# A change to a kernel

A Trainium2 kernel in raw Bass. Each change is traced through the code before it is run; then its result is given, and at the end why.

## The inputs

From the reference program:

~~~python
D_MODEL = 1024
BATCH = 1
SEQ = 256
DEPTH = 2
N_CONV_LAYERS = DEPTH // 2
N_ATTN_LAYERS = DEPTH - N_CONV_LAYERS
N_HEADS = 8
HEAD_DIM = D_MODEL // (2 * N_HEADS)
V_HEAD_DIM = 2 * HEAD_DIM
CONV_WIDTH = 31
FFN_CONV_WIDTH = 3
D_FF = ((8 * D_MODEL // 3 + 255) // 256) * 256
N_BUCKETS = 32
MAX_DISTANCE = 128
MAX_EXACT = N_BUCKETS // 2
Q_BLOCK = 128
EPS = 1e-6
N_MIXERS = 2
CHUNK = 64
RMS_EPS = 1e-6
RWKV_HEAD = 64
RWKV_HEADS = D_MODEL // RWKV_HEAD
DECAY_LORA = max(32, int(round(1.8 * D_MODEL ** 0.5 / 32)) * 32)
A_LORA = max(32, int(round(1.8 * D_MODEL ** 0.5 / 32)) * 32)
GATE_LORA = max(32, int(round(0.6 * D_MODEL ** 0.8 / 32)) * 32)
GN_EPS = 64e-5
N_SHIFT_MIX = 6
SGU_BLOCK = 128
D_SGU = D_MODEL
SGU_GROUPS = 8
SGU_GROUP_DIM = D_SGU // SGU_GROUPS
LN_EPS = 1e-5
D_FF_2 = -(-8 * D_MODEL // (3 * 256)) * 256
N_A = (DEPTH + 1) // N_MIXERS + (0 if N_MIXERS == 2 else 0)
N_B = DEPTH // N_MIXERS
_drawn_inputs = setup_inputs
def setup_inputs(seed=0):
    out = dict(first_inputs(seed))
    for name, value in second_inputs(seed + 1).items():
        if name != "x":
            out[name + "_2"] = value
    return out
def setup_inputs(seed=0):
    import zlib
    import numpy as np
    out = dict(_drawn_inputs(seed))
    spreads = {}
    factors = {'cm_b1': 2.966, 'rwkv_gn_b_2': 3.584, 'sgu_b_in_2': 4.847, 'sgu_ln_b_2': 8.0}
    for name, (base, spread) in spreads.items():
        noise = np.random.default_rng([zlib.crc32(name.encode()), seed]).standard_normal(out[name].shape)
        drawn = base * np.exp(spread * noise) if base else spread * noise
        out[name] = __import__('jax').numpy.asarray(drawn.astype(out[name].dtype))
    for name, factor in factors.items():
        out[name] = (out[name] * factor).astype(out[name].dtype)
    return out
~~~

## The kernel

This version passes the check below. Parts that the changes do not touch are left out, as marked.

~~~python
from contextlib import ExitStack
import math
import numpy as np
import concourse.bass as bass
from concourse import mybir
F32 = mybir.dt.float32
F32R = mybir.dt.float32r
ALU = mybir.AluOpType
ACT = mybir.ActivationFunctionType
AX_X = mybir.AxisListType.X
ds = bass.ds
P = 128
D = 1024
T = 256
DC = D // P
DFF = 2816
FC = DFF // P
# ... lines 18 to 21 left out
HEADS = 8
HEAD_DIM = 64
# ... lines 24 to 28 left out
RH = 16
RN = 64
LORA = 64
# ... lines 32 to 34 left out
KT, KT_DOWN = DC, FC // 2
# ... lines 36 to 91 left out
COL = {}
# ... lines 93 to 99 left out
CCOL = {}
_at = 0
for _n, _c in CONSTS:
    CCOL[_n] = _at
    _at += _c
NCONST = _at
TABLES = [("of_taps", 2 * TURNS), ("to_waves", 2 * TURNS), ("from_waves", WT * T)]
for _n, _c in TABLES:
    CCOL[_n] = _at
# ... lines 109 to 111 left out
def constants():
# ... lines 113 to 123 left out
    bucket = np.where(n < 16, n, np.minimum(large, 31)).astype(int)
# ... lines 125 to 145 left out
def program(nc, w8, w11, wmod, par, con, xin, relb, crow, lora_in, lora_out, sgu_ws, sgu_bs, out):
    scratch = nc.dram_tensor("rel_bias_rows", (HEADS, 384), F32, kind="Internal").ap()
    with ExitStack() as ctx:
        used = {}
        def S(name):
            if name not in used:
                used[name] = ctx.enter_context(nc.semaphore(name))
            return used[name]
# ... lines 154 to 167 left out
        X = fixed("X", [P, DC, T])
        par_sb = fixed("par_sb", [P, NPAR])
        con_sb = fixed("con_sb", [P, NCONST])
        root_at = top[0]
        root = fixed("root", [P, 2, T])
        inv = fixed("inv", [P, 2, T])
# ... lines 174 to 193 left out
        OH = at(2, "OH", [P, DC, T], F32R)
# ... lines 195 to 230 left out
        bias = at(11, "bias", [P, HEADS, T], F32R)
# ... lines 232 to 244 left out
        xs = at(9, "xs", [P, DC, T]), at(7, "xs_a", [P, DC, T]), at(8, "xs_g", [P, DC, T])
        l1 = at(10, "l1", [P, DC, 2 * LORA + 2 * P])
        l2 = at(12, "l2", [P, 3, D])
# ... lines 248 to 250 left out
        W_ = at(9, "W_", [P, DC, T])
        A_ = at(7, "A_", [P, DC, T])
        G_ = at(10, "G_", [P, DC, T])
# ... lines 254 to 265 left out
        BLK, NB, MAT = 32, 4, 2 * RH
# ... lines 267 to 273 left out
        VR = nc.alloc_sbuf_tensor_at("VR", [P, 2, D], F32, offset=hi_at)
# ... lines 275 to 294 left out
        ps01, ps23, ps45 = (ctx.enter_context(nc.psum_tensor(n, [P, 1024], F32)) for n in ("ps01", "ps23", "ps45"))
        PS = [x[:, 512 * n:512 * (n + 1)] for x in (ps01, ps23, ps45) for n in range(2)]
# ... lines 297 to 300 left out
        def col(name, n=0):
            return par_sb[:, COL[name] + n:COL[name] + n + 1]
        def cols(name, n, m):
            return par_sb[:, COL[name] + n:COL[name] + n + m]
        def const(name, width=P):
            return con_sb[:, CCOL[name]:CCOL[name] + width]
# ... lines 307 to 312 stand in the diff
        mm_done, evac_done = S("mm_done"), S("evac_done")
        mod_done = S("mod_done")
        par_landed, con_landed, x_landed = S("par_landed"), S("con_landed"), S("x_landed")
        operand_ready = S("operand_ready")
        ready_at, n = {}, 0
        for name in ("conv_up", "conv_down", "ffn0_up", "att_k", "att_q", "att_out", "ffn1_up", "rw_k", "rw_r",
# ... lines 319 to 323 left out
        for k, name in enumerate(("ffn0_down", "ffn1_down", "glu0_down", "glu1_down")):
# ... lines 325 to 356 left out
        FIRST_HEADS, OWN_STEPS = 5, 13
        SPREAD_BANK = 2, 7, 6, 2, 7, 4, 5, 3
        def weighed_at(m):
            return PS[7 if m < OWN_STEPS else 4 + m % 2][:, (m % 2) * P:(m % 2 + 1) * P]
        def head_sums(first, end):
            return PS[7 if end <= FIRST_HEADS else 3][:, T + 4 * first:T + 4 * end]
# ... lines 363 to 368 stand in the diff
                return
            eng.wait_ge(sem, value)
        def bodies(eng, name, body, peel_first=False, peel_last=False, peel_all=False):
            n = COUNT[name] // SLOTS
            if peel_all:
                for i in range(n):
                    body(i, i == n - 1)
                return
            a, b = int(peel_first), n - int(peel_last)
# ... lines 378 to 394 left out
            def add(self, ins):
                ins.then_inc(self.sem, 1)
                self.n += 1
# ... lines 398 to 403 left out
        def _(sp):
            sp.dma_start(cond[0:1], crow).then_inc(S("c_landed"), 16)
            def load_mod(m, s):
                wait(sp, mod_done, slot_free(m, s) if isinstance(m, int) else m)
# ... lines 408 to 412 left out
            def load_unit(name, i, r):
                kt = TILES[name]
                src = w8 if kt == KT else w11
                wait(sp, lo_made, START[name] - 3 + r + 4 * i)
# ... lines 417 to 428 left out
            def lora_weights():
                sp.wait_ge(evac_done, START["rw_k"])
                sp.dma_start(l1[:], lora_in.rearrange("p (c n) -> p c n", c=DC)).then_inc(S("late_landed"), 16)
                sp.dma_start(l2[:], lora_out.rearrange("p (c n) -> p c n", c=3)).then_inc(S("late_landed"), 16)
# ... lines 433 to 439 left out
            for m in range(MOD_START):
                load_mod(m, SLOT_OF[m])
                if m == 1:
                    sp.dma_start(con_sb[:, 0:EARLY], con[:, 0:EARLY]).then_inc(con_landed, 16)
# ... lines 444 to 446 left out
                if m == 9:
                    sp.dma_start(of_taps[:].rearrange("p a f -> p (a f)"),
                                 con[:, CCOL["of_taps"]:CCOL["of_taps"] + 2 * TURNS]).then_inc(S("filter_table"), 16)
# ... lines 450 to 452 left out
            def body(name, i):
                for r in range(SLOTS):
# ... lines 455 to 463 left out
                    if name == "conv_up" and isinstance(i, int) and i == 0 and r == SLOTS - 1:
                        sp.dma_start(tables[:], con[:, CCOL["to_waves"]:NTABLES]).then_inc(S("late_landed"), 16)
# ... lines 466 to 468 left out
            for name in NAMES:
                if name == "conv_down":
                    sp.dma_start(con_sb[:, EARLY:NCONST], con[:, EARLY:NCONST]).then_inc(S("late_landed"), 16)
# ... lines 472 to 484 left out
        def _(pe):
# ... lines 486 to 495 left out
            def to_waves(c):
                pe.wait_ge(S("dft_lo"), u_lo(c))
                wait(pe, S("spectrum_made"), c)
# ... lines 499 to 510 left out
            def from_waves(c):
                pe.wait_ge(S("dft_lo"), p_lo(c))
                wait(pe, S("cv_ready"), c)
# ... lines 514 to 530 left out
            def filter_waves():
# ... lines 532 to 540 left out
                for c in range(DC):
                    wait(pe, S("dft_hi"), c if c >= 2 else 0)
# ... lines 543 to 547 left out
            def two_units(name, oh, ol, fresh, after_chunk, beside):
                start = START[name]
                for r in range(2):
                    pe.wait_ge(lo_made, start + r + 1)
                    if not fresh:
                        wait(pe, evac_done, start + r - 3)
# ... lines 554 to 568 left out
            def layer(name, oh, ol, between=None, peel_first=False, fresh=False, after_chunk=None, beside=0, amid=None,
                      peel_all=False, together=False):
                kt, start = TILES[name], START[name]
                down = kt == KT_DOWN
                def body(i, last):
                    both = together and isinstance(i, int) and i == 0
                    if both:
                        two_units(name, oh, ol, fresh, after_chunk, beside)
                        for r in range(2):
                            if between and start:
                                between(i, r)
                    for r in range(2 if both else 0, SLOTS):
                        u = start + 4 * i + r
                        k0 = kt * (r % 2) if down else 0
                        bank = PS[r - r % 2 if down else r]
                        pe.wait_ge(lo_made, u + 1)
                        if not (fresh and isinstance(i, int) and i == 0):
                            wait(pe, evac_done, u - 3)
                        elif r == 0:
                            pe.wait_ge(evac_done, start)
                        for k in range(kt):
                            if r == 0 or (down and r == 1):
                                pe.wait_ge(S("hidden_split") if down else operand_ready, ready_at[name] + k0 + k + 1)
                            w = slice(k * P, (k + 1) * P)
                            first = k == 0 and (not down or r % 2 == 0)
                            final = k == kt - 1 and (not down or r % 2 == 1)
                            pe.matmul(bank[:, 0:T], lo[:, r, w], oh[:, k0 + k], start=first, stop=False)
                            pe.matmul(bank[:, 0:T], hi[:, r, w], ol[:, k0 + k], start=False, stop=False)
                            ins = pe.matmul(bank[:, 0:T], hi[:, r, w], oh[:, k0 + k], start=False, stop=final)
                            if amid and k == kt // 2 - 1:
                                amid(i, r)
                            if after_chunk and isinstance(i, int) and i == 0 and r < 3:
                                after_chunk(r, k)
                            if beside and isinstance(i, int) and i == 0 and r == 0 and k < kt - 1:
                                keep_busy(1, 7, beside)
                        ins.then_inc(mm_done, 1)
                        if between:
                            between(i, r)
                bodies(pe, name, body, peel_first=together or peel_first, peel_all=peel_all)
# ... lines 608 to 611 left out
            def spread_inverse(key, x):
                pe.wait_ge(S("inverse_made"), INVERSES[key])
                for h in range(2):
                    ins = pe.matmul(SPREAD[:, x * T + h * P:x * T + (h + 1) * P], tok[:, x, 2 + h:3 + h].to_broadcast([P, P]),
                                    ident, start=True, stop=True)
# ... lines 617 to 715 left out
            def scores(n):
# ... lines 717 to 720 left out
                wait(pe, S("att_exp"), 2 * n - 2)
# ... lines 722 to 724 left out
                for c in range(2):
                    rows = slice(HEAD_DIM * c, HEAD_DIM * (c + 1))
# ... lines 727 to 729 left out
            def turn_probs(m):
                pe.wait_ge(S("att_probs"), m + 1)
                wait(pe, S("aT_copied"), m)
# ... lines 733 to 740 left out
            def weigh_values(m):
                pe.wait_ge(S("v_copied"), 2 * (m // 2) + 2)
                pe.wait_ge(S("aT_copied"), m + 1)
                wait(pe, S("o_copied"), m)
# ... lines 745 to 764 left out
            def attend(s):
                if s % 2 == 0 and s >= 6:
                    wait(pe, S("o_copied"), s - 3)
# ... lines 768 to 779 left out
            for u in range(DC):
# ... lines 781 to 783 left out
                wait(pe, S("v_copied"), 2 * u - 2)
# ... lines 785 to 836 left out
            def kk_sum(c):
                pe.wait_ge(S("kksq_ready"), c + 1)
                half_sums(PS[4][0:RH, 0:T], (root, inv)[c % 2][:, 0], c).then_inc(S("kk_summed"), 1)
# ... lines 840 to 842 left out
            layer("rw_k", OH, OL, kk_sums, beside=P, together=True)
# ... lines 844 to 846 left out
            for k in range(DC):
                for j in range(2):
                    pe.wait_ge(S("xs_ready"), DC * j + k + 1)
                    ins = pe.matmul(PS[j][LORA * j:LORA * (j + 1), 0:T], l1[:, k, LORA * j:LORA * (j + 1)], xs[j][:, k],
                                    start=(k == 0), stop=(k == DC - 1))
                    if k == DC - 1:
# ... lines 853 to 885 stand in the diff
                for odd in range(2):
                    wait(pe, S("dg_made"), 4 * half_of + 2 * odd)
                    for q in range(4):
                        for j in range(NB):
                            for tb, b in ((0, 2 * half_of + odd), (1, 2 * half_of + 1 - odd)):
                                rows, c, blk = rows_of(b), 4 * half_of + q, slice(BLK * j, BLK * (j + 1))
                                ins = pe.matmul(PS[4 + tb][blk, (4 * b + q) * BLK:(4 * b + q + 1) * BLK],
                                                Bt_[rows, c, tb * P + BLK * j:tb * P + BLK * (j + 1)],
                                                AR[rows, c, tb, 0, blk], start=True, stop=True)
                                if (q, j) == (3, NB - 1):
                                    ins.then_inc(S("dg_made"), 1)
            def decayed_products(tb, g):
                wait(pe, S("at_copied"), 4 * tb + g)
# ... lines 899 to 925 left out
            for g in range(8):
                wait(pe, S("rwt_copied"), g - 3)
# ... lines 928 to 933 left out
            def gram(tb, g, qs, even_k, odd_k, even_b, odd_b):
                to = (g, even_k, even_b), (g + 1, odd_k, odd_b)
                for q in qs:
                    n = q - qs[0]
                    for b, pk, pb in to:
                        rows, tok, c = rows_of(b), slice(tb * P, (tb + 1) * P), 4 * (b // 2) + q
                        pe.matmul(PS[pk[n // 2]][:, (n % 2) * T:(n % 2 + 1) * T], Kt_[rows, c, tok],
                                  AR[rows, c, tb].rearrange("p a t -> p (a t)"), start=True, stop=True)
                    for b, pk, pb in to:
                        rows, tok, c = rows_of(b), slice(tb * P, (tb + 1) * P), 4 * (b // 2) + q
# ... lines 944 to 999 left out
            def z_part(k):
# ... lines 1001 to 1004 left out
                for b in (g, g + 1):
                    for q in range(4):
                        v = VR[:, tb, head(b, q) * RN:(head(b, q) + 1) * RN]
                        dst = bank_of(k)[:, (4 * (b % 2) + q) * RN:(4 * (b % 2) + q + 1) * RN]
# ... lines 1009 to 1110 left out
            for c in range(DC):
                wait(pe, S("gn_scaled"), c // 2 - 2)
# ... lines 1113 to 1143 left out
            def spatial(g):
                wait(pe, S("sgu_used"), g - 3)
# ... lines 1146 to 1157 left out
        def _(act):
            def weights_hi(name, i, r, kt):
                u = START[name] + 4 * i + r + LEAD
                s = (r + LEAD) % SLOTS
                act.wait_ge(raw_landed[s], 16 * (START[name] // 4 + (r + LEAD) // SLOTS + 1) + 16 * i)
                wait(act, mm_done, u - 3)
                act.activation(hi[:, s, 0:kt * P], raw[:, s, 0:kt * P], ACT.Copy).then_inc(hi_made, 1)
# ... lines 1165 to 1167 left out
            def layer(name, evacuate, peel_first=False, hold=False, peel_all=False, made=0, third=False):
                start, kt, nxt = START[name], TILES[name], next_tiles(name)
                def body(i, last):
                    for r in range(SLOTS):
                        if isinstance(i, int) and i == 0 and r < made:
                            pass
                        elif not (last and r >= LEAD):
                            weights_hi(name, i, r, kt)
                        elif nxt and not hold:
                            weights_hi(name, i, r, nxt)
                        if third and last and r == SLOTS - 1:
                            weights_hi(name, i, SLOTS, nxt)
                        evacuate(i, r, start + 4 * i + r)
                bodies(act, name, body, peel_first=peel_first or start == 0 or made > 0, peel_last=(nxt != kt or start == 0 or third),
                       peel_all=peel_all)
            def copy_out(dst, func=ACT.Copy, b=None, scale=1.0):
                def evacuate(i, r, u):
                    act.wait_ge(mm_done, u + 1)
                    c = 4 * i + r
                    o = dst[:].rearrange("p c t -> p (c t)")[:, ds(T * c, T)]
                    if b is None:
                        ins = act.activation(o, PS[r][:, 0:T], func, scale=scale)
                    else:
                        ins = act.activation(o, PS[r][:, 0:T], func, bias=par_sb[:, ds(COL[b[0]] + b[1] + c, 1)])
                    ins.then_inc(evac_done, 1)
# ... lines 1193 to 1199 stand in the diff
                    if down and r % 2 == 0:
                        return
                    act.wait_ge(mm_done, u + 1)
                    c = 2 * i + r // 2 if down else 4 * i + r
                    src = PS[r - 1 if down else r][:, 0:T]
                    if biased:
                        act.activation(flatSQ[:, ds(T * c, T)], src, ACT.Square, bias=par_sb[:, ds(COL["cm_b2"] + c, 1)]
                                       ).then_inc(S("ysq_ready"), 1)
                        act.activation(flatY[:, ds(T * c, T)], src, ACT.Identity, scale=gain(c), bias=bgain[:, ds(c, 1)]
                                       ).then_inc(evac_done, 1)
                    else:
                        act.activation(flatSQ[:, ds(T * c, T)], src, ACT.Square).then_inc(S("ysq_ready"), 1)
                        act.activation(flatY[:, ds(T * c, T)], src, ACT.Copy, scale=gain(c)
# ... lines 1213 to 1218 left out
            def take_root(dst, sums, mean, e, summed, count, done):
                act.wait_ge(summed, count)
                act.activation(dst, sums, ACT.Sqrt, scale=mean, bias=e).then_inc(done, 1)
            def scaled_hi(n, gain):
                for c in range(0, DC, 2):
                    for k in (c, c + 1):
                        wait_x(act, n - 1, k)
                        act.activation(OH[:, k], X[:, k], ACT.Copy, scale=gain(k)).then_inc(S("oh_ready"), 1)
# ... lines 1227 to 1253 left out
            def conv_ffn_up(name, l):
                def evacuate(i, r, u):
# ... lines 1256 to 1260 left out
                    wait(act, S("prod_made"), pair - 1)
                    act.activation(tmp[:, kind, q], PS[r][:, 0:T], ACT.Identity, scale=flatpar[:, ds(w, 1)],
                                   bias=flatpar[:, ds(b, 1)]).then_inc(S("tap2_made"), 1)
# ... lines 1264 to 1286 left out
            act.activation(tapsT[0:TAPS].rearrange("p c n -> p (c n)"), ps01[0:TAPS], ACT.Copy).then_inc(S("dft_hi"), 1)
            act.preload_act_table(ACT.Sigmoid)
            for c in range(DC):
                act.wait_ge(S("dft_summed"), SUMMED["filter", c])
                both = (ps01 if c % 2 else ps23)[:].rearrange("p (a n) -> p a n", a=2)[:, :, 0:TURNS]
                act.activation(filters[:, c], both, ACT.Copy).then_inc(S("dft_hi"), 1)
                if c in (1, 2):
                    act.wait_ge(raw_landed[c - 1], 16)
                    act.activation(hi[:, c - 1, 0:KT * P], raw[:, c - 1, 0:KT * P], ACT.Copy).then_inc(hi_made, 1)
            norm(0, [(OH, 0, 0)])
            def gated_hi(c):
# ... lines 1298 to 1300 left out
                act.activation(utH[:, c % 2].rearrange("p h n -> p (h n)"), PS[4][:, 0:T], ACT.Copy).then_inc(S("dft_hi"), 1)
# ... lines 1302 to 1307 left out
            def conv_out(c):
                act.wait_ge(S("dft_summed"), SUMMED["from", c])
                act.activation(cv[:, c], PS[7][:, 0:T], ACT.Identity, bias=col("cm_dwb", c)).then_inc(S("cv_ready"), 1)
            def conv_up(i, r, u):
# ... lines 1312 to 1319 left out
                wait(act, evac_done, START["conv_up"] + 4 * i + r - 3)
                act.activation(tmp[:, 0, r // 2], PS[r][:, 0:T], ACT.Sigmoid,
                               bias=par_sb[:, ds(COL["cm_b1"] + DC + c, 1)]).then_inc(S("glu_gate"), 1)
                if c == 0:
                    act.wait_ge(S("late_landed"), 32)
                    act.activation(dH[:].rearrange("p h f -> p (h f)"), tables[:, 0:2 * TURNS], ACT.Copy).then_inc(S("dft_hi"), 1)
                if c == 1:
                    act.activation(cH[:].rearrange("p k t -> p (k t)"), tables[:, 2 * TURNS:], ACT.Copy).then_inc(S("dft_hi"), 1)
# ... lines 1328 to 1341 left out
            for c in range(DC + 1):
                if c < DC:
                    act.wait_ge(S("cv_scaled"), c + 1)
                    act.activation(Y[:, c], cv[:, c], ACT.Silu, bias=col("cm_ln_b", c)).then_inc(S("cv_silu"), 1)
                if c:
                    act.wait_ge(S("cv_silu"), c)
                    act.activation(OH[:, c - 1], Y[:, c - 1], ACT.Copy).then_inc(S("oh_ready"), 1)
# ... lines 1349 to 1357 left out
            def query_hi(c):
                act.wait_ge(S("ht_ready"), 2 * DC + c + 1)
                act.activation(PH[:, c], HT[:, c], ACT.Identity, bias=mods[:, 48 + c:49 + c]).then_inc(S("oh_ready"), 1)
# ... lines 1361 to 1371 left out
            def queries_and_biases(i, r, u):
                queries_out(i, r, u)
                if 4 * i + r == 1:
                    act.wait_ge(S("lam_sum"), 1)
                    act.activation(small[:, 4:6], PS[7][:, 0:2], ACT.Exp).then_inc(S("lam_exp"), 1)
                if 4 * i + r == 2:
                    act.wait_ge(S("bias_landed"), 16)
                    act.wait_ge(operand_ready, ready_at["att_q"] + DC)
                    act.activation(identR[:], ident, ACT.Copy).then_inc(S("bias_hi"), 1)
                    act.activation(bias[:], biasrev[:, :, ::-1], ACT.Copy, scale=-1.0).then_inc(S("bias_hi"), 1)
            layer("att_q", queries_and_biases, peel_all=True)
            NA = 2 * HEADS
            def exponents(n):
# ... lines 1385 to 1387 left out
                wait(act, S("att_probs"), n - 1)
                for c in range(2):
                    act.activation(pr[:, s, c, 0:nk], banks[c][:, T - nk:T], ACT.Exp, scale=-1.0,
                                   bias=small[:, 8 + 2 * s + c:9 + 2 * s + c],
                                   accum_out=small[:, 12 + 2 * s + c:13 + 2 * s + c]).then_inc(S("att_exp"), 1)
            def turned_probs(m):
                nk = P * (m % 2 + 1)
                act.wait_ge(S("aT_done"), m + 1)
                wait(act, S("pv_done"), m - 3)
                act.activation(aT[:, m % 4, 0:nk], PS[6][:, (m % 2) * P:(m % 2) * P + nk], ACT.Copy).then_inc(S("aT_copied"), 1)
            def head_out(m):
# ... lines 1399 to 1402 left out
                if m % 2:
                    act.wait_ge(S("o_copied"), m + 1)
                    wait(act, S("ostat_done"), h - 1)
# ... lines 1406 to 1410 left out
            def head_hi(c):
                act.wait_ge(S("o_normed"), c + 1)
                act.activation(OH[:, c], O[:, c], ACT.Copy).then_inc(S("oh_ready"), 1)
# ... lines 1414 to 1442 left out
            def mixed_hi(n, dst, chunks):
                for c in chunks:
                    act.wait_ge(S("xt_ready"), DC * n + c + 1)
                    act.activation(dst[:, c], xt[:, c % 4], ACT.Copy).then_inc(S("xh_ready"), 1)
            mixed_hi(0, OH, range(DC))
            def keys_out(i, r, u):
                k = 4 * i + r
                act.wait_ge(mm_done, u + 1)
                wait(act, S("kk_summed"), k - 1)
                act.activation((root, inv)[k % 2][:, 0], PS[r][:, 0:T], ACT.Square, scale=col("k_k", k)
                               ).then_inc(S("kksq_ready"), 1)
                act.activation(K_[:, k], PS[r][:, 0:T], ACT.Copy).then_inc(evac_done, 1)
# ... lines 1455 to 1484 stand in the diff
                    for g in (2 * k, 2 * k + 1):
                        act.wait_ge(S("cum_ready"), g + 1)
                        act.activation(E1[:, 4 * g:4 * g + 4], cum[:, 4 * g:4 * g + 4], ACT.Exp, scale=-KAPPA
                                       ).then_inc(S("e1_ready"), 1)
                        act.wait_ge(S("e1_ready"), g + 1)
                        act.activation(E2[:, 4 * g:4 * g + 4], cum[:, 4 * g:4 * g + 4], ACT.Exp, scale=KAPPA
                                       ).then_inc(S("e2_ready"), 1)
                copy_out(R_)(i, r, u)
                if k in (5, 6):
                    act.wait_ge(S("abt_made"), 2 * (k - 4))
# ... lines 1495 to 1501 stand in the diff
                act.wait_ge(S("at_done"), n + 1)
                act.activation(flat(AT[:, 4 * n:4 * n + 4]), PS[6 + n % 2][:, :], ACT.Copy).then_inc(S("at_copied"), 1)
            def values_out(i, r, u):
                k = 4 * i + r
                if k == 0:
                    act.wait_ge(S("k_scaled"), 4)
# ... lines 1508 to 1511 left out
            layer("rw_v", values_out, peel_first=True, hold=True)
            for g in range(8):
                act.wait_ge(S("rwt_done"), g + 1)
                dst = (VR if g < 4 else Btok)[:, (g % 4) // 2, (g % 2) * 512:(g % 2 + 1) * 512]
                act.activation(dst, PS[g % 4][:, :], ACT.Copy).then_inc(S("rwt_copied"), 1)
            def blocks_of(bank, rows, width):
                return bank[rows, :].rearrange("p (n w) -> p n w", w=width)
            def place_diagonal(b):
                rows = slice(BLK * b, BLK * (b + 1))
                act.activation(TT[rows, :, rows], TTd[rows], ACT.Copy).then_inc(S("diag_placed"), 1)
            act.wait_ge(S("tm_made"), 1)
            act.activation(Tm[BLK:2 * BLK, :, BLK:], Tm[BLK:2 * BLK, :, 0:BLK], ACT.Copy).then_inc(S("level_by_act"), 1)
# ... lines 1524 to 1558 left out
            def y_copy(k):
                tb, g = PAIRS[k]
                act.wait_ge(S("yc_done"), k + 1)
                act.activation(Yc[:, 2 * g:2 * g + 4, tb * P:(tb + 1) * P],
                               bank_of(k)[:, :].rearrange("p (q t) -> p q t", q=4), ACT.Copy).then_inc(S("yc_copied"), 1)
# ... lines 1564 to 1568 left out
            for c in range(4):
                act.activation(G2[:, c], G_[:, c], ACT.Copy, scale=col("gn_w", c)).then_inc(S("g_scaled"), 1)
            z_copy(2)
            for c in range(4, DC):
                act.activation(G2[:, c], G_[:, c], ACT.Copy, scale=col("gn_w", c)).then_inc(S("g_scaled"), 1)
# ... lines 1574 to 1591 left out
            for p in range(DC // 2):
                act.wait_ge(S("yg_ready"), p + 1)
                act.activation(OH[:, 2 * p:2 * p + 2], Yc[:, 2 * p:2 * p + 2], ACT.Copy).then_inc(S("oh_ready"), 2)
# ... lines 1595 to 1615 left out
            def gate_norm(i, r, u):
# ... lines 1617 to 1624 left out
                if k in (4, 5):
                    for c in range(4 * (k - 4), 4 * (k - 4) + 4):
                        act.wait_ge(S("v_scaled"), c + 1)
                        act.activation(Vs_[:, c], Vs_[:, c], ACT.Identity, bias=col("sgu_ln_b", c)).then_inc(S("vn_ready"), 1)
                if k == 6:
                    for g in range(4):
                        act.wait_ge(S("turned"), g + 3)
                        act.activation(VNT[:, g // 2, 4 * (g % 2):4 * (g % 2) + 4].rearrange("p g c -> p (g c)"),
                                       PS[4 + g][:, :], ACT.Copy).then_inc(S("turned_copied"), 1)
            layer("sgu_u", gate_norm, peel_first=True, peel_all=True, third=True)
            for c in range(DC):
                act.wait_ge(S("us_ready"), c + 1)
                act.activation(OH[:, c], Us_[:, c], ACT.Copy).then_inc(S("oh_ready"), 1)
# ... lines 1638 to 1645 left out
        def _(dve):
            chain = Chain(dve, S("dve_chain"))
# ... lines 1648 to 1660 left out
            def layer(name, evacuate=None, peel_all=False, peel_first=False, hold=False, ahead=None, made=0, last_riders=True, third=False, results_first=False):
                start, kt, nxt = START[name], TILES[name], next_tiles(name)
                def body(i, last):
                    for r in range(SLOTS):
                        if ahead:
                            ahead(i, r)
                        if evacuate and results_first:
                            evacuate(i, r, start + 4 * i + r)
                        if isinstance(i, int) and i == 0 and r < made:
                            pass
                        elif not (last and r >= LEAD):
                            weights_lo(name, i, r, kt)
                        elif nxt and not hold:
                            weights_lo(name, i, r, nxt)
                        if third and last and r == SLOTS - 1:
                            weights_lo(name, i, SLOTS, nxt)
                        if evacuate and not results_first:
                            evacuate(i, r, start + 4 * i + r)
                        for m, s, landed in riders(name, i, r) if last_riders or not (last and r == SLOTS - 1) else ():
                            mod_unit(m, s, landed)
                if peel_all:
                    for i in range(COUNT[name] // SLOTS):
                        body(i, i == COUNT[name] // SLOTS - 1)
                else:
                    bodies(dve, name, body, peel_first=peel_first or made > 0, peel_last=(nxt != kt or third))
# ... lines 1686 to 1699 left out
                def add(c, m=2):
                    dve.wait_ge(S("y_scaled"), DC * n + c + m)
                    dve.tensor_tensor(X[:, c:c + m], X[:, c:c + m], Y[:, c:c + m], ALU.add).then_inc(S("x_added"), m)
# ... lines 1703 to 1872 left out
            def rows_out(i, r, u):
                if 4 * i + r == 2:
                    dve.wait_ge(S("rows_done"), 1)
                    dve.tensor_tensor(xt[0:HEADS].rearrange("p a t -> p (a t)")[:, 0:384], PS[7][0:HEADS, 0:384],
                                      con_sb[0:HEADS, CCOL["future"]:CCOL["future"] + 384], ALU.add).then_inc(S("bias_rows"), 1)
# ... lines 1878 to 1884 left out
            def product(q, pair, a, b):
                dve.wait_ge(S("silu_made"), pair + 1)
                wait(dve, S("hidden_split"), pair - 1)
# ... lines 1888 to 1905 left out
            def glu_up(name, n):
                def evacuate(i, r, u):
# ... lines 1908 to 1914 left out
                    dve.tensor_tensor(tmp[:, 0, q], PS[r - 1][:, 0:T], inv[:, 1], ALU.mult).then_inc(S("gate_scaled"), 1)
                    dve.tensor_tensor(tmp[:, 1, q], PS[r][:, 0:T], inv[:, 1], ALU.mult).then_inc(evac_done, 2)
# ... lines 1917 to 1929 left out
            def key_out(k):
                dve.wait_ge(mm_done, START["att_k"] + k + 1)
                dve.tensor_tensor(K[:, k], PS[k % 4][:, 0:T], inv[:, 1], ALU.mult).then_inc(evac_done, 1)
# ... lines 1933 to 1968 left out
            def value_out(c):
                dve.wait_ge(mm_done, START["att_v"] + c + 1)
                wait(dve, S("v_turned"), c - 1)
# ... lines 1972 to 1977 left out
            def lowest(n):
                s, nk = n % 2, P * (n % 2 + 1)
                wait(dve, S("att_exp"), 2 * n - 2)
# ... lines 1981 to 1984 left out
            def probabilities(m):
# ... lines 1986 to 1988 left out
                wait(dve, S("aT_done"), m - 1)
# ... lines 1990 to 2039 left out
            def mixed(dst, j, c, sem):
                stt(out=dst, in0=XX[:, c], scalar=col("mix", DC * j + c), in1=H[:, c, 1:], op0=ALU.mult, op1=ALU.add
                    ).then_inc(sem, 1)
            def mixed_xt(j, n, c):
                wait(dve, operand_ready, ready_at["rw_k"] + DC * n + c - 3)
# ... lines 2045 to 2049 left out
            for p in range(DC // 2 + 1):
# ... lines 2051 to 2063 left out
                if p:
                    for k in (c - 2, c - 1):
                        mixed_lo(0, OH, OL, k)
            def low_rank_inputs(i, r, u):
                k = 4 * i + r
                if k < 4:
                    for c in range(4 * (k % 2), 4 * (k % 2) + 4):
                        mixed(xs[k // 2][:, c], 3 + k // 2, c, S("xs_ready"))
                else:
                    p = 2 * (k - 4)
                    for c in (p, p + 1):
                        mixed_xt(0, 1, c)
                    if p:
# ... lines 2077 to 2082 stand in the diff
                    mixed_lo(1, RH2, RL2, DC - 2 + c)
            dve.wait_ge(mm_done, START["rw_r"])
            for c in range(DC + 2):
                if c < DC:
                    mixed_xt(2, 2, c)
                if c >= 2:
                    mixed_lo(2, OH, OL, c - 2)
            chain.add(dve.memset(cum[:, :, 0:1], 0.0))
# ... lines 2091 to 2097 stand in the diff
            chain.link(dve.tensor_copy(mid[:, 0], cum[:, :, P // 2]))
            for g in range(4):
                js = slice(4 * g, 4 * g + 4)
                dve.tensor_tensor(cum[:, js], cum[:, js], mid[:, 0, js].unsqueeze(2).to_broadcast([P, 4, P + 1]), ALU.subtract
                                  ).then_inc(S("cum_ready"), 1)
            dve.wait_ge(S("stage_root"), 4)
            chain.link(dve.tensor_scalar(inv[0:RH, 1], inv[0:RH, 1], 1e-12, None, ALU.max))
            dve.reciprocal(inv[0:RH, 1], inv[0:RH, 1]).then_inc(S("kkinv_ready"), 1)
            chain.add(stt(out=centre, in0=heads_ones, scalar=-1 / RN, in1=ident, op0=ALU.mult, op1=ALU.add))
            def flat_blocks(x, p):
                return x[:, 2 * p:2 * p + 2].rearrange("p c (b t) -> p (c b) t", b=2)
            def key_direction(c):
                dve.wait_ge(S("kk_spread"), c + 1)
                stt(out=KK[:, c], in0=K_[:, c], scalar=col("k_k", c), in1=PS[5 + c % 3][:, 0:T], op0=ALU.mult, op1=ALU.mult
# ... lines 2112 to 2127 left out
            def key_parts(i, r, u):
# ... lines 2129 to 2147 left out
                if k >= 6:
                    dve.wait_ge(S("key_scale"), 4 * (k - 5))
                    for p in (2 * k - 12, 2 * k - 11):
                        two = slice(2 * p, 2 * p + 2)
                        dve.tensor_tensor(K_[:, two], K_[:, two], A_[:, two], ALU.mult).then_inc(S("k_scaled"), 1)
# ... lines 2153 to 2188 left out
            def gram_masks(k, b):
                dve.wait_ge(S("gram_done"), 2 * k + b % 2 + 3)
                wait(dve, S("yc_done"), k - 1)
# ... lines 2192 to 2205 left out
            def state_out(k):
# ... lines 2207 to 2209 left out
                for b in (g, g + 1):
                    rows, first = rows_of(b), head(b, 0)
# ... lines 2212 to 2218 left out
            def level_copy(to, bank, rows, width):
                dve.tensor_copy(to, blocks_of(bank, rows, width)).then_inc(S("level_by_dve"), 1)
# ... lines 2221 to 2270 left out
            dve.wait_ge(S("stage_root"), 5)
            dve.reciprocal(products[0:RH], root[0:RH, 0]).then_inc(S("gninv_ready"), 1)
# ... lines 2273 to 2467 left out
~~~

## The check

Each version is built for the chip and then run in the instruction-level simulator with its race detector on. The run must end, and the outputs must be finite and agree with the reference within bounds. A version can fail by a data race, a semaphore race, a deadlock, NaN or inf, wrong values, a read of memory that it has not written, or a refusal by the build. The simulator fills memory that was never written with NaN and refuses most reads of bytes that still belong to an earlier tile.

## Change 1, to the kernel above

~~~diff
--- before.py
+++ after.py
@@ -307,6 +307,8 @@
         eps, ln_eps, gn_eps = (con_sb[:, CCOL["eps"] + n:CCOL["eps"] + n + 1] for n in range(3))
         ident, ones, heads_ones = const("ident"), const("ones"), const("heads")
         centre = const("bucket")
+        REST = 32
+        fold = con_sb[:, CCOL["bucket"] + P:CCOL["bucket"] + P + REST]
         raw_landed = [S(f"raw_landed{s}") for s in range(SLOTS)]
         mod_landed = [S(f"mod_landed{s}") for s in range(EARLY_SLOTS)]
         hi_made, lo_made = S("hi_made"), S("lo_made")
@@ -363,6 +365,8 @@
         PAIRS = [(tb, g) for tb in range(2) for g in (0, 2)]
         TOKEN_HALVES = slice(0, RN), slice(RN, P)
         HALVES = [(0, BLK), (2 * BLK, 3 * BLK)]
+        PAIR_AT = [max(3 * c - 1, 0) for c in range(DC)]
+        GATE_AT = [3 * c + 4 for c in range(DC - 1)] + [3 * DC - 1]
         block = ctx.enter_context(nc.Block())
         def wait(eng, sem, value):
             if isinstance(value, int) and value <= 0:
@@ -853,33 +857,50 @@
                         ins.then_inc(S("lora1_done"), 1)
             kk_sum(DC - 1)
             pe.wait_ge(evac_done, START["rw_r"])
-            for j in range(2):
-                for k in range(DC):
-                    pe.wait_ge(S("xs_ready"), 2 * DC + k + 1)
-                    ins = pe.matmul(PS[2 + j][:, 0:T], l1[:, k, 2 * LORA + P * j:2 * LORA + P * (j + 1)], xs[2][:, k],
-                                    start=(k == 0), stop=(k == DC - 1))
-                ins.then_inc(S("lora1_done"), 1)
-            for j in range(3 * DC):
-                bank = PS[5 + j % 3]
-                wait(pe, S("lora2_used"), j - 2)
-                if j < 2 * DC:
-                    c, b = j // 2, j % 2
+            def gate_rest(k):
+                rows = slice(REST * (k % 4), REST * (k % 4 + 1))
+                return pe.matmul(PS[3][rows, 0:T], l1[:, k, 2 * LORA + P:2 * LORA + P + REST], xs[2][:, k], start=(k < 4), stop=(k >= 4))
+            for k in range(DC):
+                pe.wait_ge(S("xs_ready"), 2 * DC + k + 1)
+                ins = pe.matmul(PS[2][:, 0:T], l1[:, k, 2 * LORA:2 * LORA + P], xs[2][:, k], start=(k == 0), stop=(k == DC - 1))
+                if k == DC - 1:
+                    ins.then_inc(S("lora1_done"), 1)
+                if k % 4 == 3:
+                    for m in range(k - 3, k + 1):
+                        ins = gate_rest(m)
+            ins.then_inc(S("lora1_done"), 1)
+            def second_factors(c):
+                for b in range(2):
                     rows = slice(LORA * b, LORA * (b + 1))
+                    if c >= 2:
+                        pe.wait_ge(S("lora2_used"), PAIR_AT[c - 2] + b + 1)
                     pe.wait_ge(S("lora1_used"), b + 1)
-                    ins = pe.matmul(bank[:, 0:T], l2[rows, 0, c * P:(c + 1) * P], root[rows, 0], start=True, stop=True)
-                else:
-                    c = j - 2 * DC
-                    pe.wait_ge(S("lora1_used"), 4)
-                    pe.matmul(bank[:, 0:T], l2[:, 1, c * P:(c + 1) * P], root[:, 1], start=True, stop=False)
-                    ins = pe.matmul(bank[:, 0:T], l2[:, 2, c * P:(c + 1) * P], inv[:, 0], start=False, stop=True)
-                ins.then_inc(S("lora2_done"), 1)
+                    pe.matmul(PS[5 + b][:, c % 2 * T:(c % 2 + 1) * T], l2[rows, 0, c * P:(c + 1) * P], root[rows, 0],
+                              start=True, stop=True).then_inc(S("lora2_done"), 1)
+            def gate_factors(c):
+                if c >= 2:
+                    pe.wait_ge(S("lora2_used"), GATE_AT[c - 2] + 1)
+                pe.wait_ge(S("lora1_used"), 5)
+                dst = PS[7][:, c % 2 * T:(c % 2 + 1) * T]
+                pe.matmul(dst, l2[:, 1, c * P:(c + 1) * P], root[:, 1], start=True, stop=False)
+                pe.matmul(dst, l2[0:REST, 2, c * P:(c + 1) * P], inv[0:REST, 0], start=False, stop=True
+                          ).then_inc(S("lora2_done"), 1)
+            second_factors(0)
+            second_factors(1)
+            pe.wait_ge(S("lora1_used"), 4)
+            pe.matmul(PS[3][0:REST, T:2 * T], fold, inv[:, 0], start=True, stop=True).then_inc(S("lora1_done"), 1)
+            gate_factors(0)
+            for c in range(2, DC):
+                second_factors(c)
+                gate_factors(c - 1)
+            gate_factors(DC - 1)
             def kk_spreads(i, r):
                 k = 4 * i + r
-                if k == 0:
+                if k == 1:
                     pe.wait_ge(S("lora2_used"), 3 * DC)
                     pe.wait_ge(S("kkinv_ready"), 1)
                     pe.wait_ge(S("head_rows_made"), 1)
-                for c in range(3 * k, min(3 * k + 3, DC)):
+                for c in range(max(3 * k - 3, 0), min(3 * k, DC)):
                     wait(pe, S("kk_ready"), c - 2)
                     spread_halves(PS[5 + c % 3][:, 0:T], head_rows_k, inv[0:RH, 1], c).then_inc(S("kk_spread"), 1)
             def diagonal_products(half_of):
@@ -1193,7 +1214,8 @@
                 return evacuate
             flatY, flatSQ = (x[:].rearrange("p c t -> p (c t)") for x in (Y, SQ))
             def with_square(n, down, gain, biased=False):
-                act.preload_act_table(ACT.Sqrt)
+                if n not in (2, 4):
+                    act.preload_act_table(ACT.Sqrt)
                 if n < 4:
                     act.wait_ge(S("gate_ready"), n + 1)
                 def evacuate(i, r, u):
@@ -1455,30 +1477,38 @@
                 if k >= 4:
                     mixed_hi(1, RH2, range(2 * (k - 4), 2 * (k - 4) + 2))
             layer("rw_k", keys_out, made=2)
-            act.preload_act_table(ACT.Tanh)
+            act.preload_act_table(ACT.Sigmoid)
             act.wait_ge(S("lora1_done"), 1)
             act.activation(root[0:LORA, 0], PS[0][0:LORA, 0:T], ACT.Tanh).then_inc(S("lora1_used"), 1)
             act.wait_ge(S("lora1_done"), 2)
             act.activation(root[LORA:P, 0], PS[1][LORA:P, 0:T], ACT.Copy).then_inc(S("lora1_used"), 1)
-            act.preload_act_table(ACT.Sigmoid)
-            mixed_hi(2, OH, range(DC))
+            mixed_hi(2, OH, range(DC - 4))
             act.wait_ge(S("lora1_done"), 3)
             act.activation(root[:, 1], PS[2][:, 0:T], ACT.Sigmoid).then_inc(S("lora1_used"), 1)
             act.wait_ge(S("lora1_done"), 4)
-            act.activation(inv[:, 0], PS[3][:, 0:T], ACT.Sigmoid).then_inc(S("lora1_used"), 1)
-            for j in range(3 * DC):
-                act.wait_ge(S("lora2_done"), j + 1)
-                src = PS[5 + j % 3][:, 0:T]
-                if j == 2 * DC:
-                    act.activation(inv[0:RH, 1], PS[4][0:RH, 0:T], ACT.Sqrt).then_inc(S("stage_root"), 1)
-                    act.preload_act_table(ACT.Exp)
-                if j >= 2 * DC:
-                    ins = act.activation(G_[:, j - 2 * DC], src, ACT.Copy)
-                elif j % 2 == 0:
-                    ins = act.activation(W_[:, j // 2], src, ACT.Sigmoid, bias=col("w0", j // 2))
-                else:
-                    ins = act.activation(A_[:, j // 2], src, ACT.Sigmoid, bias=col("a0", j // 2))
-                ins.then_inc(S("lora2_used"), 1)
+            act.activation(inv[:, 0], PS[3][:, 0:T], ACT.Copy).then_inc(S("lora1_used"), 1)
+            def second_out(c):
+                for b, (dst, bias) in enumerate(((W_, "w0"), (A_, "a0"))):
+                    act.wait_ge(S("lora2_done"), PAIR_AT[c] + b + 1)
+                    act.activation(dst[:, c], PS[5 + b][:, c % 2 * T:(c % 2 + 1) * T], ACT.Sigmoid, bias=col(bias, c)
+                                   ).then_inc(S("lora2_used"), 1)
+            def gate_out(c):
+                act.wait_ge(S("lora2_done"), GATE_AT[c] + 1)
+                act.activation(G_[:, c], PS[7][:, c % 2 * T:(c % 2 + 1) * T], ACT.Copy).then_inc(S("lora2_used"), 1)
+            second_out(0)
+            second_out(1)
+            act.wait_ge(S("lora1_done"), 5)
+            act.activation(inv[0:REST, 0], PS[3][0:REST, T:2 * T], ACT.Sigmoid).then_inc(S("lora1_used"), 1)
+            gate_out(0)
+            for c in range(2, DC):
+                if c < 6:
+                    mixed_hi(2, OH, [c + 2])
+                second_out(c)
+                gate_out(c - 1)
+            gate_out(DC - 1)
+            weights_hi("rw_r", 0, 0, KT)
+            act.activation(inv[0:RH, 1], PS[4][0:RH, 0:T], ACT.Sqrt).then_inc(S("stage_root"), 1)
+            act.preload_act_table(ACT.Exp)
             def decays(i, r, u):
                 k = 4 * i + r
                 if k < 2:
@@ -1495,7 +1525,7 @@
                     for c in range(4 * (k - 5), 4 * (k - 5) + 4):
                         act.activation(A_[:, c], A_[:, c], ACT.Identity, scale=col("k_a", c), bias=mid_ka[:, c:c + 1]
                                        ).then_inc(S("key_scale"), 1)
-            layer("rw_r", decays, peel_first=True)
+            layer("rw_r", decays, peel_first=True, made=1)
             def flat(x):
                 return x.rearrange("p q t -> p (q t)")
             def at_copy(n):
@@ -2077,6 +2107,7 @@
                         for c in (p - 2, p - 1):
                             mixed_lo(1, RH2, RL2, c)
             layer("rw_k", low_rank_inputs, peel_all=True, made=1)
+            chain.add(dve.tensor_reduce(fold, ident.rearrange("p (j i) -> p i j", i=REST), AX_X, ALU.add))
             for c in range(DC):
                 mixed(xs[2][:, c], 5, c, S("xs_ready"))
                 if c < 2:
@@ -2091,7 +2122,7 @@
             chain.add(dve.tensor_scalar(mid_ka[:], cols("k_a", 0, DC), -1.0, 1.0, ALU.mult, ALU.add))
             for j in range(2 * DC):
                 if j % 2 == 0:
-                    dve.wait_ge(S("lora2_used"), j + 1)
+                    dve.wait_ge(S("lora2_used"), PAIR_AT[j // 2] + 1)
                 chain.add(dve.tensor_tensor_scan(cum[:, j, 1:P + 1], ones, W_[:, j // 2, (j % 2) * P:(j % 2 + 1) * P], 0.0,
                                                  ALU.mult, ALU.add))
             chain.sync()
~~~

### Trace

1. Diff in order, no judgement.
 - Names: `REST = 32`; `fold`, columns P..P+32 past `CCOL["bucket"]` in `con_sb`; `PAIR_AT`, `GATE_AT`.
 - PE: gate projection into PS[2] plus four 32-row strips of PS[3]; a `fold` matmul into `PS[3][0:32, T:2T]`; second factors into halves of PS[5], PS[6], gates into halves of PS[7]; `kk_spreads` one unit later.
 - ACT: one Sqrt preload made conditional; Sigmoid preload replaces Tanh; `mixed_hi(2)` split; evacuation by `second_out`/`gate_out`; one early `weights_hi`; Sqrt of PS[4] at the end; `made=1` for rw_r.
 - DVE: `fold` reduced from `ident`; the scan's wait uses `PAIR_AT`.

2. Widths. GATE_LORA is round(0.6·256/32)·32 = 160 = 128 + 32, so the second gate part has 32 real rows. `l1[:, k, 2 * LORA + P:2 * LORA + P + REST]` lies inside the declared `2 * LORA + 2 * P` columns, and `l2[0:REST, 2]` takes the first 32 rows. The packing code for those rows is left out; 160 agrees with the slices.

3. `fold` values. The reduce of `ident` viewed as p,i,j over j gives fold[p,i] = 1 when p mod 32 = i. As lhsT [128,32] against `inv[:, 0]` it sums the four strips. Strip q holds k = q (start) and k = q+4 (stop); together they cover 0..7. The `start` of strip 1 does not erase strip 0, since the Trainium skill's PSUM page says `first_mm` clears bits only in the quadrants written.

4. Who writes `fold` before the PE reads it? DVE issues the reduce before `mixed(xs[2][:, c], 5, c, S("xs_ready"))`, and PE waits `xs_ready` up to 24 before the fold matmul. VectorE is a FIFO, and those waits name increments of later DVE instructions. The old bucket table's reader precedes `dve.wait_ge(S("rows_done"), 1)` in `conv_down`, as far as the lines show. The full width of "bucket" is left out.

5. `lora1_done`/`lora1_used`. Increments of done: 1, 2 (low rank), 3 (PS[2] at k=7), 4 (last `gate_rest`), 5 (fold). Used: Tanh 1, Copy 2, Sigmoid 3, Copy 4, Sigmoid of the folded strip 5. The fold matmul waits used 4, so ACT has finished reading PS[3]. ACT overwrites `inv[0:REST, 0]` only after done 5. Gates wait used 5. This handoff of PS[3] is ordered.

6. `lora2` indices. PE order is pair0 (0,1), pair1 (2,3), gate0 4, pair2 (5,6), gate1 7, ..., pair7 (20,21), gate6 22, gate7 23. `PAIR_AT` = 0,2,5,8,...,20; `GATE_AT` = 4,7,...,22,23. ACT issues its evacuations in the same order, 24 in all, matching `3 * DC`. DVE's `PAIR_AT[j // 2] + 1` covers W_ of that chunk.

7. Can the split `mixed_hi` deadlock? ACT makes 0..3; DVE then finishes lo 0..3 and stops at lo 4 for `xh_ready`. ACT supplies 4 in its c=2 trip, after pairs 0, 1 and gate 0, which need only PE. PE's `xs_ready` increments precede that point on DVE. Chunks 4,5,6,7 come at c = 2,3,4,5. It closes.

8. Early `weights_hi("rw_r", 0, 0, KT)`. The layer's boundary `last and r >= LEAD` fits LEAD = 2, so this is unit START+2, slot 2; its wait is `mm_done` ≥ START-1, met by rw_k. The load waits `lo_made` START-1, also met there. `made=1` skips exactly r=0. No increment is doubled.

9. `kk_spreads`: k=1 gives 0..2, k=2 gives 3..5, k=3 gives 6,7. PE reaches unit 1 with weights made two units ahead, so a consumer waiting at k=0 does not obviously stop it; the DVE lines that would show it are partly left out. Its banks 5..7 wait `lora2_used` 24. PS[4] is read by Sqrt after PE's `kk_sum(DC - 1)`, through later `lora2_done`.

10. Aliases and tables. G_ shares region 10 with `l1`; the first `gate_out` waits for an instruction that follows all `l1` readers on PE. W_ and A_ overwrite xs[0], xs[1] after their readers. Tanh is in the sigmoid set by the Trainium skill's ScalarE page, so one preload serves both.

11. Bank halves. Before, job j had bank 5 + j%3 and `wait(pe, S("lora2_used"), j - 2)`: a bank was written only after its previous content was evacuated. Now `PS[5 + b][:, c % 2 * T:(c % 2 + 1) * T]` places chunks c and c+1 in the same 2 KiB bank, and the wait is `PAIR_AT[c - 2] + b + 1`. Can PE write one half while ACT reads the other?
 - c=0, b=0: PE writes PS[5] columns 0..255, done 1. ACT waits done 1 and reads it.
 - c=1, b=0: no `lora2_used` wait; `lora1_used` ≥ 1 has long been met. PE writes PS[5] columns 256..511. Nothing orders this against ACT's read for chunk 0.
 - c=3, b=0: PE waits used `PAIR_AT[1]+1` = 3 and writes PS[5] 256..511, while ACT reads chunk 2 in 0..255 (used 6). The intervening `gate_factors(1)` waits only for 5. Unordered.
 - c=7: PE waits used 15, while ACT's chunk 6 read gives 18. Unordered.
 - Gates: `gate_factors(1)` has no `lora2_used` wait while `gate_out(0)` reads the other half of PS[7]; `gate_factors(2)` waits 5, while `gate_out(1)` is 8.

12. Is that harmless because bytes differ? The Trainium skill's PSUM page says a TensorE write and a ScalarE read on one bank and quadrant collide even at disjoint columns, and that PSUM must be guarded by bank. All 128 partitions are in both accesses. In the kernel, `turn_probs(m)` uses halves of PS[6] but waits `aT_copied` for m, so it orders every evacuation before the next write.

13. Row tiles. PS[5] always gets row group 0..63 and PS[6] 64..127, so no mixed row tiles there. The gate's K=128 then K=32 matmuls overlap in rows 0..31 and issue in order.

14. Weighing. Values, counts and handoffs hold. What remains is the pair PE write / ACT read in one bank of PS[5], PS[6] and PS[7], with no wait between them in almost every trip. PE usually works on another bank in between, so actual overlap depends on timing, but no semaphore orders the accesses. The forecast is a PSUM bank conflict, first at PS[5] between chunk 0's evacuation and chunk 1's matmul.

Verdict before the run: it fails with a data race (chance of passing: 35 in 100).

### Result

The version failed with a data race.

~~~text
PsumBankConflict: PSUM bank conflict (core 0): Activation READ(ps45) and the earlier PE WRITE(ps45) both use PSUM bank 5, partitions 0-31, and nothing orders them: the earlier instruction is PE instruction #5353 and engine Activation is only synchronized with PE instructions through #5351.
Prior Instruction I-4709 :  PE Matmult wait:S[lora1_used]>=1 out=[dt.float32@ps45_set+768:[[1024, 128], [1, 256]]] in=[dt.float32@root_56_set:[[512, 64], [1, 256]], dt.float32@l2_123_set+128:[[3072, 64], [1, 128]]] start_tensor_calc=True stop_tensor_calc=True tile_size=(64, 128) tile_position=(0, 0)  update:S[lora2_done]++1
Current Instruction I-9456 : ACT Activation wait:S[lora2_done]>=1 out=[dt.float32@W__127_set:[[2048, 128], [1, 256]]] in=[dt.float32@ps45_set+512:[[1024, 128], [1, 256]], dt.float32@par_sb_54_set+933:[[1021, 128], [1, 1]], 1, 0] func=ActivationFunctionType.Sigmoid  update:S[lora2_used]++1
~~~

## Trying a fix

Step 11 found it: bank 5 in ps45 is PS[5]. Chunk 0's read, at offset 512, waits `lora2_done` 1; chunk 1's write I-4709, at offset 768, has no `lora2_used` wait. Waiting for chunk c - 1 cures PS[5], PS[6] and, likewise, PS[7].

~~~diff
--- before.py
+++ after.py
@@ -873,12 +873,12 @@
                 for b in range(2):
                     rows = slice(LORA * b, LORA * (b + 1))
-                    if c >= 2:
-                        pe.wait_ge(S("lora2_used"), PAIR_AT[c - 2] + b + 1)
+                    if c >= 1:
+                        pe.wait_ge(S("lora2_used"), PAIR_AT[c - 1] + b + 1)
                     pe.wait_ge(S("lora1_used"), b + 1)
                     pe.matmul(PS[5 + b][:, c % 2 * T:(c % 2 + 1) * T], l2[rows, 0, c * P:(c + 1) * P], root[rows, 0],
                               start=True, stop=True).then_inc(S("lora2_done"), 1)
             def gate_factors(c):
-                if c >= 2:
-                    pe.wait_ge(S("lora2_used"), GATE_AT[c - 2] + 1)
+                if c >= 1:
+                    pe.wait_ge(S("lora2_used"), GATE_AT[c - 1] + 1)
                 pe.wait_ge(S("lora1_used"), 5)
                 dst = PS[7][:, c % 2 * T:(c % 2 + 1) * T]
~~~

Each bank is now written only after its previous chunk is read. ACT evacuates pair c - 1 and gate c - 2 before it needs pair c or gate c - 1, so the tighter waits close no cycle, and the total stays 24. The remaining risk lies in what this first fault may have hidden: the full width of "bucket" behind `fold`, the later `kk_spreads`, and the early `weights_hi`, all of which rest partly on lines left out. Chance of passing: 80 in 100.

The patched version passed the check.

The run shows that no unordered conflict of the patched version was reported in the simulator; it was not run on a chip. The patch cures the fault and, with this placement, adds no more order than the bank needs. It gives up having both halves of a bank in flight: PE can no longer write a chunk while ACT reads the one before it in the same bank. The `GATE_AT` hunk for PS[7] was not tested alone.

## Why change 1 failed

The deciding rule is ordering by bank and partitions, whatever the columns; the message states it and the Trainium skill's PSUM page has it too. Before the change, `wait(pe, S("lora2_used"), j - 2)` meant that the bank's previous job, j-3, was evacuated.

On a chip the outputs can suffer as well: the skill reports error 1004 and wrong reads for such a pair even at disjoint columns, when they overlap in time. Neither version was run on a chip.

The trace in hindsight. The forecast was right, and the cause is the one reported. Step 11 decided it, with its c=1, b=0 trip, and step 12 supplied the bank rule. Two details are loose: in step 11 the 5 that `gate_factors(1)` waits for is a `lora1_used` count, since it has no `lora2_used` wait, and in step 12 the parts of PS[6], as ACT reads them, are columns 0..127 and 128..383, not halves. Recounted: `PAIR_AT[1]+1` is 3, `PAIR_AT[5]+1` is 15, chunk 6's read is 18, `GATE_AT[0]+1` is 5 and `gate_out(1)` is 8. The PS[6] and PS[7] pairs were not named by the message; the patched version orders them by the same kind of wait. Its pass settles in the simulator the open points of steps 2, 4, 7, 8 and 9, since the patch leaves those lines alone. Step 7 rested on the left-out `mixed_lo`, step 8 on an unprinted `LEAD`, and steps 2 and 4 on unprinted packing and widths.

To carry over. When a change packs two double-buffered PSUM results into halves of one bank, check that each matmul is ordered against the evacuation of the other half as well, either by its own wait or by the evacuation waiting for it, because engines must be ordered by bank and quadrant, not by columns.
